# A change to a kernel

A Trainium2 kernel in Tile. Each change is traced through the code before it is run; then its result is given, and at the end why.

## The inputs

From the reference program:

~~~python
D_MODEL = 1024
BATCH = 1
SEQ = 256
DEPTH = 2
MLA_HEADS = 8
MLA_Q_RANK = 512
MLA_KV_RANK = 256
MLA_NOPE = 128
MLA_ROPE = 64
MLA_V = 128
ROPE_THETA = 10000.0
Q_BLOCK = 128
NSA_HEADS = 16
NSA_GROUPS = 4
NSA_DK = 96
NSA_DV = 64
CMP_LEN = 32
CMP_STRIDE = 16
SEL_BLOCK = 64
SEL_TOPN = 16
WINDOW = 512
NSA_Q_BLOCK = 64
N_BRANCH = 3
FORCE = 1e6
REL_BUCKETS = 32
REL_MAX_DIST = 128
D_FF = 2816
N_EXPERTS = 8
TOP_K = 2
D_FF_EXPERT = 3584
MOE_BLOCK = 256
LN_EPS = 1e-5
RMS_EPS = 1e-6
kernel_name = 'hybrid_mla_nsa_deepnorm_moe'
~~~

The reference program's inputs, by name, type and shape:

~~~text
x: float32 [1, 256, 1024]
mla_w_in: float32 [1, 1024, 832]
mla_q_norm: float32 [1, 512]
mla_w_q_up: float32 [1, 512, 1536]
mla_kv_norm: float32 [1, 256]
mla_w_kv_up: float32 [1, 256, 2048]
mla_w_out: float32 [1, 1024, 1024]
nsa_w_in: float32 [1, 1024, 3504]
nsa_cmp_pe_k: float32 [1, 32, 96]
nsa_cmp_w1_k: float32 [1, 32, 96, 96]
nsa_cmp_w2_k: float32 [1, 96, 96]
nsa_cmp_pe_v: float32 [1, 32, 64]
nsa_cmp_w1_v: float32 [1, 32, 64, 64]
nsa_cmp_w2_v: float32 [1, 64, 64]
nsa_w_out: float32 [1, 1024, 1024]
rel_bias: float32 [32, 16]
ffn_w_gate: float32 [1, 1024, 2816]
ffn_w_up: float32 [1, 1024, 2816]
ffn_w_down: float32 [1, 2816, 1024]
moe_w_router: float32 [1, 1024, 8]
moe_w_gate: float32 [1, 8, 1024, 3584]
moe_w_up: float32 [1, 8, 1024, 3584]
moe_w_down: float32 [1, 8, 3584, 1024]
ln_mix_g: float32 [2, 1024]
ln_mix_b: float32 [2, 1024]
ln_ffn_g: float32 [2, 1024]
ln_ffn_b: float32 [2, 1024]
~~~

## The kernel

This version passes the check below. Parts that the changes do not touch are left out, as marked.

~~~python
import math
from collections import deque
from contextlib import ExitStack
import concourse.bass as bass
import concourse.tile as tile
from concourse import mybir
F32 = mybir.dt.float32
F32R = mybir.dt.float32r
I32 = mybir.dt.int32
AF = mybir.ActivationFunctionType
ALU = mybir.AluOpType
AX = mybir.AxisListType
# ... lines 13 to 18 left out
FE = 3584
FF = 2816
NJ = FE // 512
def body(tc, a, out, tap=None, upto=9):
# ... lines 23 to 25 left out
    ctx.enter_context(tc.manual_schedule(engines={mybir.EngineType.PE}))
    man = ctx.enter_context(ExitStack())
    man.enter_context(tc.manual_schedule(engines={mybir.EngineType.DVE, mybir.EngineType.Activation, mybir.EngineType.Pool}))
    cp = ctx.enter_context(tc.tile_pool(name="const", bufs=1))
    st = ctx.enter_context(tc.tile_pool(name="stream", bufs=1))
    xp = ctx.enter_context(tc.tile_pool(name="xs", bufs=1))
# ... lines 32 to 35 left out
    def nm(p):
        uid[0] += 1
        return f"{p}{uid[0]}"
    def f(ap):
        return ap.bitcast(F32)
# ... lines 41 to 47 left out
    def slot(pool_, tag, bufs=1):
        return lambda: pool_.tile([128, 2048], F32, tag=tag, bufs=bufs, name=nm("raw"))
# ... lines 50 to 86 left out
    def split_half(raw, i, own=None, later=False, done=None, n_=None):
# ... lines 88 to 98 left out
        def rest():
            (pool if later == "pool" else dve).tensor_tensor(lo[:, :h], src, f(hi[:, :h]), op=ALU.subtract)
            if done:
                done()
# ... lines 103 to 109 left out
        def w(k, c0=0, c1=None):
            return tuple(t[:, k % (na // 2), c0:nb if c1 is None else c1] for t in parts[k // (na // 2)])
# ... lines 112 to 121 left out
    plan, chunks, halves, ring, nload, last_in = [], {}, deque(), deque(), [0], {}
# ... lines 123 to 130 left out
    def add(key, src, shape, uses, own=None, auto=True, where="raw"):
# ... lines 132 to 140 left out
        chunks[key] = c
        halves.extend([(c, 0), (c, 1)])
    def fetch(c):
        assert all(z.whole[1] for z in c.prev), c.key
        c.raw = load(c.src, c.shape, c.where)
# ... lines 146 to 153 left out
    def pump(n=1, later=False):
        for _ in range(n):
            if not halves:
                return
            c, i = halves[0]
            if c.raw is None or c.blocked:
                return
            if c.own is None:
                if not free:
                    if ring[0][0].uses[ring[0][1]] > 0:
                        return
                    free.append(ring.popleft()[2])
                    if len(free) + len(ring) > ring_n[0]:
                        given.append(free.pop())
                        continue
                n_ = free.popleft()
                ring.append((c, i, n_))
            elif i == 0:
                c.own = c.own()
            halves.popleft()
            def done(c=c, i=i):
                c.whole[i] = True
                loads()
            c.parts[i] = split_half(c.raw, i, c.own, later, done, None if c.own else n_)
# ... lines 178 to 180 left out
        def w(k, c0=0, c1=None):
            i = k // (na // 2)
            while c.parts[i] is None:
                m = len(halves)
                pump()
                assert len(halves) < m, (key, k, halves[0][0].key, ring[0][0].key if ring else None)
            if not c.whole[i]:
                flush()
            c.uses[i] -= 1
            assert c.uses[i] >= 0, key
            return tuple(t[:, k % (na // 2), c0:nb if c1 is None else c1] for t in c.parts[i])
        return w
    ring_n, given = [HL], []
    auto = [True]
    def mm3(o, l, r, first, last):
        lh, ll = l
        rh, rl = r
        pe.matmul(o, lh, rh, start=first, stop=False)
        pe.matmul(o, lh, rl, start=False, stop=False)
        pe.matmul(o, ll, rh, start=False, stop=last)
        if auto[0]:
            pump()
    def sl(pair, *ix):
        return pair[0][ix], pair[1][ix]
    def now(thunks):
        for th in thunks:
            th()
    fq = deque()
    def fill(n):
        for _ in range(min(n, len(fq))):
            fq.popleft()()
    C = cp.tile([128, a["consts"].shape[1]], F32, name="consts")
    sp.dma_start(C[:, 0:128], a["consts"][:, 0:128])
    x0 = xp.tile([128, 2, D], F32, tag="xna", bufs=1, name="x0")
# ... lines 215 to 225 left out
    def own_x():
        return [xp.tile([128, 2048], F32R, tag=z, bufs=1, name=nm("wox")) for z in ("xTh", "xTl")]
# ... lines 228 to 230 left out
        return [xo.tile([128, 2048], F32R, tag="xe", bufs=2, name=nm("woe")) for _ in range(2)]
    def own_m():
        return [ep.tile([128, 2048], F32R, tag=z, bufs=1, name=nm("wom")) for z in ("y", "s2")]
# ... lines 234 to 239 left out
    for kp in range(4):
        add(("mo", kp), *rows(a["mla_w_out"][0], kp), 4, own_x if kp == 1 else None)
    def add_gu(i, own=None):
        for q, w in (("g", wg), ("u", wu)):
            add((q, i), w[:, :, i * 256:(i + 1) * 256], (8, 256), 8, own if q == "g" else None)
    def add_d(i, own=None):
        add(("d", i), *rows(a["ffn_w_down"][0], i), 4, own)
# ... lines 247 to 253 left out
    add(("vs",), wn[:, :, 2560:2816], (8, 256), 8)
    for i in range(2):
        add(("vg", i), wn[:, 4 * i:4 * i + 4, 3200:3504], (4, 304), 4, None if i else own_e)
# ... lines 257 to 259 left out
    cols = [(k, c, c0 + 128 * c) for k, c0, n in cols for c in range(n)]
    for i in range(0, len(cols), 2):
        for j, (k, c, c0) in enumerate(cols[i:i + 2]):
            ctile[k, c] = i // 2, j
        add(("ct", i // 2), [wn[:, :, c0:c0 + 128] for _, _, c0 in cols[i:i + 2]], (16, 128), 8)
    if len(cols) % 2:
        c = plan[-1]
        c.uses[1], c.whole[1] = 0, True
        halves.pop()
    for kp in range(4):
        add(("no", kp), *rows(a["nsa_w_out"][0], kp), 4, own_x if kp == 1 else None,
            where=["xnb", "lng", "raw", "raw"][kp])
    def moe_src(key):
        k, e, j, i = key[:4]
        if k == "md":
            if key[4:]:
# ... lines 276 to 279 left out
        v = a["moe_w_gate" if k == "mg" else "moe_w_up"][0, e].rearrange("(k p) n -> p k n", p=128)
        return v[:, 4 * i:4 * i + 4, j * 512:(j + 1) * 512], (4, 512)
    def moe_keys():
        prev = None
        for e in range(E):
            for j in range(NJ):
                for k in ("mg", "mu"):
                    yield from ((k, e, j, i) for i in range(2))
                if prev:
                    yield from (("md", *prev, i) for i in range(2))
                prev = e, j
        yield from (("md", *prev, i, 1) for i in range(2))
    first = [["four"] * 2] * 4 + ["raw"] * 5 + ["s1", "xe", "xTh", "xTl", "xna", "xe", "s2", "x3Tl", ["whi", "wlo"]]
    then = ["raw"] * 5 + ["s1", "xTh", "xTl", "xna", "s2", "x3Tl", ["whi", "wlo"]]
    keys = list(moe_keys())
    seq = first + then * 4 + (then + ["x3Th"]) * 30
    for n, key in enumerate(keys):
# ... lines 297 to 299 left out
        add(key, *moe_src(key), 4 if n < 4 else 2, own_m if n == 0 else None, auto=n >= len(first), where=where)
# ... lines 301 to 307 left out
    ident = off["ident"]
    trim = off["tri"]
    utri = off["utri"]
    iota = off["iota"]
# ... lines 312 to 322 left out
    def bc_load(g, b, p=None, tag="lng"):
        t = (p or xp).tile([128, 2, D], F32, tag=tag, bufs=1, name=nm("lng"))
# ... lines 325 to 327 left out
    def new_xT():
        return (xp.tile([128, 8, 256], F32R, tag="xTh", bufs=1, name=nm("xTh")),
                xp.tile([128, 8, 256], F32R, tag="xTl", bufs=1, name=nm("xTl")))
    def evac2(hi, lo, src, hv=None):
        act.copy(hi, src)
        dve.tensor_tensor(lo, src, f(hi), op=ALU.subtract)
    def transpose_x(xn, xT, t, kk, bank=None):
        p = (bank or pT)()
        for i in range(4):
            k = 4 * kk + i
            pe.transpose(p[:, i * 128:(i + 1) * 128], xn[:, t, k * 128:(k + 1) * 128], ident)
        evac2(*(z[:, 4 * kk:4 * kk + 4, t * 128:(t + 1) * 128] for z in xT), p.rearrange("p (k n) -> p k n", k=4))
    def rpow(o, i):
        pool.tensor_tensor(o, i, nhalf.to_broadcast(list(i.shape)) if i.shape[-1] > 1 else nhalf, op=ALU.pow)
    H = [slice(0, 512), slice(512, 1024)]
    def ln_sums():
        return xp.tile([128, 16], F32, tag="lnst", bufs=2, name=nm("lnst"))
    def ln_scr():
        return xp.tile([128, 512], F32, tag="lnsc", bufs=1, name=nm("lnsc"))
    def ln_square(sm, r, hf, scr):
        if hf == 0:
            dve.tensor_scalar(sm[:, 2:3], sm[:, 0:1], -2.0 / D, None, op0=ALU.mult)
        act.activation(scr, r[:, H[hf]], AF.Square, bias=sm[:, 2:3], accum_out=sm[:, 3 + hf:4 + hf])
    def ln_mean(sm):
        dve.tensor_scalar(sm[:, 5:6], sm[:, 0:1], sm[:, 1:2], -1.0 / D, op0=ALU.add, op1=ALU.mult)
        act.activation(sm[:, 6:7], sm[:, 5:6], AF.Square, bias=sm[:, 2:3], scale=-1.0)
    def ln_rstd(sm):
        dve.tensor_scalar(sm[:, 7:8], sm[:, 3:4], sm[:, 4:5], 1.0 / D, op0=ALU.add, op1=ALU.mult)
        dve.tensor_scalar(sm[:, 7:8], sm[:, 7:8], sm[:, 6:7], LN_EPS, op0=ALU.subtract, op1=ALU.add)
        rpow(sm[:, 8:9], sm[:, 7:8])
    def ln_gain(sm, r, z, g, hf):
        dve.scalar_tensor_tensor(z[:, H[hf]], r[:, H[hf]], sm[:, 5:6], g[:, H[hf]], op0=ALU.add, op1=ALU.mult)
    def ln_out(sm, z, b, hf):
        dve.scalar_tensor_tensor(z[:, H[hf]], z[:, H[hf]], sm[:, 8:9], b[:, H[hf]], op0=ALU.mult, op1=ALU.add)
    def ln_tile(xr, hsrc, xn, t, g, b):
        r = xn[:, t, :]
        sm = ln_sums()
        def s1():
            scr = ln_scr()
            for i, c in enumerate(H):
                dve.scalar_tensor_tensor(r[:, c], xr[:, t, c], ALPHA, hsrc[i], op0=ALU.mult, op1=ALU.add,
# ... lines 369 to 382 left out
    for kk in range(2):
        for t in range(2):
            transpose_x(x0, xT, t, kk, pT if kk else pA)
        pump(1)
# ... lines 387 to 392 left out
    def latent(j, k):
        o = krp[:64, :256] if j == 6 else lat[j][:, :256]
        mm3(o, get("win", k // 2)(k % 2, j * 128, min(j * 128 + 128, 832)), sl(xT, slice(None), k), k == 0, k == 7)
# ... lines 396 to 398 left out
    pump(2)
    auto[0] = False
    p = pT()
    pe.transpose(p[:, :6], gn, ident[:6, :6])
    dve.tensor_copy(gq, p[:, :6])
    for j in (6, 0, 1, 2, 3, 4, 5):
        for k in (6, 7):
            latent(j, k)
        if j == 6:
            act.copy(krl, krp[:64, :256])
# ... lines 409 to 412 left out
        dve.scalar_tensor_tensor(lT[1][:, j, :], p, gq[:, j:j + 1], f(lT[0][:, j, :]), op0=ALU.mult, op1=ALU.subtract)
        j0 = 4 * (j // 4)
        if j > j0:
            dve.tensor_tensor(sq[:, j0, :], sq[:, j0, :], sq[:, j, :], op=ALU.add)
    pump(3)
# ... lines 418 to 423 left out
    def q_rope(t):
        p = pA()
        for k in range(4):
            mm3(p, sl(lT, slice(None), k, slice(t * 128, t * 128 + 128)), get("qr")(k), k == 0, k == 3)
        pqr.append(p)
    def q_heads(c):
        def go(i2):
            p = pA()
            for i in range(2):
                for k in range(4):
                    mm3(p[:, i * 256:(i + 1) * 256], get("q", c)(k, (2 * i2 + i) * 128, (2 * i2 + i) * 128 + 128),
                        sl(lT, slice(None), k), k == 0, k == 3)
            return p, 4 * c + 2 * i2
        def put(p, h0):
            dve.tensor_tensor(qn[:, h0:h0 + 2, :], p.rearrange("p (i n) -> p i n", i=2),
                              rbc[:, 0, None, :].to_broadcast([128, 2, 256]), op=ALU.mult)
# ... lines 440 to 443 left out
    def rope_k():
# ... lines 445 to 447 left out
        dve.tensor_tensor(tm[:, :, 0, :], krv[:, :, 1, :], nsin, op=ALU.mult)
        dve.tensor_tensor(tm[:, :, 1, :], krv[:, :, 0, :], sin, op=ALU.mult)
        for t in range(2):
            dve.tensor_tensor(kc_[:, t], krv[:, t], cos[:, t, None, :].to_broadcast([128, 2, 32]), op=ALU.mult)
        for c in range(2):
            dve.tensor_tensor(kr2[:, :, c, :], kc_.rearrange("p t h n -> p t (h n)"),
                              tm.rearrange("p t h n -> p t (h n)"), op=ALU.add)
    def rope_kT():
        p = pT()
        for t in range(2):
            pe.transpose(p[:, t * 128:(t + 1) * 128], kr2[:, t].rearrange("p c n -> p (c n)"), ident)
        act.copy(krT, p[:, :256])
    rt = {}
    def rope_q(t):
# ... lines 462 to 465 left out
        dve.tensor_tensor(t1.rearrange("p (h n) -> p h n", h=16), qr[:, t, :].rearrange("p (h n) -> p h n", h=16),
                          cos[:, t, None, :].to_broadcast([128, 16, 32]), op=ALU.mult)
        dve.tensor_tensor(t2v[:, :, 0, :], qv[:, :, 1, :], nsin[:, t, None, :].to_broadcast([128, 8, 32]), op=ALU.mult)
        dve.tensor_tensor(t2v[:, :, 1, :], qv[:, :, 0, :], sin[:, t, None, :].to_broadcast([128, 8, 32]), op=ALU.mult)
        dve.tensor_tensor(t1, t1, t2, op=ALU.add)
        rt[t] = t1
    def rope_qT(t):
        p = pT()
        for c in range(4):
            pe.transpose(p[:, c * 128:(c + 1) * 128], rt[t][:, c * 128:(c + 1) * 128], ident)
        act.copy(qrT[:, :, t * 128:(t + 1) * 128], p.rearrange("p (c n) -> p c n", c=4))
    def kv_heads(c):
        def keys(hp):
            p = pA()
            for i in range(2):
                for k in range(2):
                    mm3(p[:, i * 256:(i + 1) * 256], get("kv", c)(k, (2 * hp + i) * 256, (2 * hp + i) * 256 + 128),
                        sl(lT, slice(None), 4 + k), k == 0, k == 1)
            h0 = 4 * c + 2 * hp
            dve.tensor_tensor(kn[:, h0:h0 + 2, :], p.rearrange("p (i n) -> p i n", i=2),
                              rbc[:, 1, None, :].to_broadcast([128, 2, 256]), op=ALU.mult)
        def vals(t):
            p = pA()
            for k in range(2):
                mm3(p.rearrange("p (i n) -> p i n", i=4), sl(lT, slice(None), 4 + k, slice(t * 128, t * 128 + 128)),
# ... lines 491 to 499 left out
    for q, (n, s2) in enumerate(((512.0, 192.0), (256.0, 1.0))):
        dve.tensor_scalar(rnat[:, q, :], psn[:, 2 * q:2 * q + 2], s2 / n, s2 * RMS_EPS, op0=ALU.mult, op1=ALU.add)
# ... lines 502 to 504 left out
    for t in range(2):
        pe.transpose(p[:, t * 64:(t + 1) * 64], krl[:, t * 128:(t + 1) * 128], ident[:64, :64])
    act.copy(kr, p[:, :128].rearrange("p (t n) -> p t n", t=2))
# ... lines 508 to 513 left out
    for q in range(2):
        for t in range(2):
            dve.tensor_scalar(dg[:, q, t, :], ident, rnat[:, q, t:t + 1], None, op0=ALU.mult)
    go, put = q_heads(0)
    pump(2)
# ... lines 519 to 522 left out
    act.copy(rbc, p.rearrange("p (q n) -> p q n", q=2))
    pq.append(go(1))
# ... lines 525 to 532 left out
    pump(2)
# ... lines 534 to 537 left out
    pump(2)
    g_ln, b_ln = bc_load(a["ln_mix_g"][0], a["ln_mix_b"][0])
    oT = tuple(xo.tile([128, 8, 256], F32R, tag="xe", bufs=2, name=nm("oT")) for _ in range(2))
    x1 = xp.tile([128, 2, D], F32, tag="xnb", bufs=1, name="x1")
    aS = {}
    BL = ((0, 0, 128), (1, 128, 256))
    def att_s(h0):
        ps = [pB(), pB()]
        for t, c0, nk in BL:
            for i, p in enumerate(ps):
                pe.matmul(p[:, c0:c0 + nk], qn[:, h0 + i, t * 128:t * 128 + 128], kn[:, h0 + i, :nk], start=True, stop=False)
            for i, p in enumerate(ps):
                c = slice(64 * i, 64 * i + 64)
                pe.matmul(p[:, c0:c0 + nk], qrT[c, h0 // 2, t * 128:t * 128 + 128], krT[c, :nk], start=False, stop=True)
        for i, p in enumerate(ps):
            sm_ = mp.tile([128, 384], F32, tag="s", bufs=3, name=nm("s"))
            nmx = mp.tile([128, 4], F32, tag="nmx", bufs=3, name=nm("nmx"))
            for t, c0, nk in BL:
                dve.tensor_tensor_reduce(sm_[:, c0:c0 + nk], p[:, c0:c0 + nk], trim[:, 256 - nk:], -1.0, 3e38,
                                         ALU.add, ALU.min, nmx[:, t:t + 1])
                act.activation(sm_[:, c0:c0 + nk], sm_[:, c0:c0 + nk], AF.Exp, bias=nmx[:, t:t + 1], scale=-1.0,
                               accum_out=nmx[:, 2 + t:3 + t])
            aS[h0 + i] = sm_, nmx
    def att_d(h):
# ... lines 562 to 564 left out
        for t, c0, nk in BL:
            dve.tensor_scalar(sm_[:, c0:c0 + nk], sm_[:, c0:c0 + nk], nmx[:, t:t + 1], None, op0=ALU.mult)
    def att_t(h):
        sm_, _ = aS.pop(h)
        p = pT()
        for b in range(3):
            pe.transpose(p[:, b * 128:(b + 1) * 128], sm_[:, b * 128:(b + 1) * 128], ident)
        pt_ = mp.tile([128, 384], F32, tag="pt", bufs=2, name=nm("ptT"))
        act.copy(pt_, p[:, :384])
        aS[h, 1] = pt_
    def att_v(h):
# ... lines 576 to 579 left out
        evac2(oT[0][:, h, :], oT[1][:, h, :], p[:, :256])
    def accum(acc, t, w, lhs, kp, nk, kks=(0, 1)):
        if acc[t] is None:
            acc[t] = [pA(), pA()]
        for kk in kks:
            k = 2 * kp + kk
            for hf in range(2):
                mm3(acc[t][hf], lhs(k, t * 128, t * 128 + 128), w(kk, hf * 512, hf * 512 + 512), k == 0, k == nk - 1)
    acc = [None, None]
    def cut(pair):
        return lambda k, c0, c1: (pair[0][:, k, c0:c1], pair[1][:, k, c0:c1])
    def wo(t, kp, kks=(0, 1)):
        accum(acc, t, get("mo", kp), cut(oT), kp, 8, kks)
    chunks["mo", 1].blocked = False
# ... lines 594 to 599 left out
    for h in range(8):
# ... lines 601 to 605 left out
        pump(2)
# ... lines 607 to 618 left out
    fp = fl.enter_context(tc.tile_pool(name="ffn", bufs=1))
    chunks["g", 0].blocked = chunks["g", 1].blocked = False
    wo(1, 1, (1,))
    pump(2)
    wo(0, 3)
    L = [ln_tile(x0, acc[t], x1, t, g_ln, b_ln) for t in range(2)]
    now(L[0])
    wo(1, 2)
    pump(2, 'pool')
# ... lines 628 to 641 left out
    pump(1)
    now(L[1][2:])
    pump(1)
# ... lines 645 to 648 left out
    def nat(q, i, t, ks=range(8)):
        if (i, t) not in pn:
            pn[i, t] = pB() if i == 0 else pA()
        c0 = 256 * (q == "u")
        for k in ks:
            mm3(pn[i, t][:, c0:c0 + 256], sl(xT, slice(None), k, slice(t * 128, t * 128 + 128)), get(q, i)(k),
                k == 0, k == 7)
    hn = {}
    def nat_h(i, t):
        p = pn.pop((i, t))
        sg = fp.tile([128, 256], F32, tag="sg", bufs=2, name=nm("sg"))
        hn[i, t] = fp.tile([128, 256], F32, tag="hh0", bufs=4, name=nm("hh"))
        act.activation(sg, p[:, :256], AF.Silu)
        dve.tensor_tensor(hn[i, t], sg, p[:, 256:], op=ALU.mult)
    def nat_T(i):
        hT = h_tiles()
        for t in range(2):
            p = pT()
            for c in range(2):
                pe.transpose(p[:, c * 128:(c + 1) * 128], hn[i, t][:, c * 128:(c + 1) * 128], ident)
            evac2(*(z[:, :, t * 128:(t + 1) * 128] for z in hT), p[:, :256].rearrange("p (c n) -> p c n", c=2))
        return hT
# ... lines 671 to 679 left out
    auto[0] = True
# ... lines 681 to 695 left out
    def ffn_gu(i):
        hT = h_tiles()
        pp = [(pT if i % 2 else pB)() for _ in range(2)]
        for q in range(2):
            for c in range(2):
                for k in range(8):
                    mm3(pp[c][:, q * 256:(q + 1) * 256], get("gu"[q], i)(k, c * 128, c * 128 + 128),
                        sl(xT, slice(None), k), k == 0, k == 7)
        for c in range(2):
            p = pp[c]
            sg = fp.tile([128, 256], F32, tag="sg", bufs=2, name=nm("sg"))
            hh = fp.tile([128, 256], F32, tag="hh", bufs=2, name=nm("hh"))
            act.activation(sg, p[:, :256], AF.Silu)
            dve.tensor_tensor(hh, sg, p[:, 256:], op=ALU.mult)
            evac2(hT[0][:, c, :], hT[1][:, c, :], hh)
        return hT
    acc = [None, None]
    hTs = {}
    def dn(t, i):
        accum(acc, t, get("d", i), lambda k, c0, c1: tuple(z[:, k % 2, c0:c1] for z in hTs[i]), i, FF // 128)
    hTs[0] = nat_T(0)
    for i in range(2, NP):
        if i == NP - 1:
            chunks["d", NP - 3].blocked = chunks["d", NP - 2].blocked = False
            chunks["vg", 0].blocked = False
# ... lines 721 to 723 left out
        if i == 4:
            p = pT()
            pe.matmul(p[:16, :384], rb, ohb, start=True, stop=True)
            act.copy(bv, p[:16, :384])
# ... lines 728 to 731 left out
    x2 = xp.tile([128, 2, D], F32, tag="xna", bufs=1, name="x2")
    auto[0] = False
    dn(0, NP - 2)
    dn(0, NP - 1)
    pump(5)
    L = [ln_tile(x1, acc[t], x2, t, g_ln, b_ln) for t in range(2)]
# ... lines 738 to 741 left out
    def dn_last(kk):
        accum(acc, 1, get("d", NP - 1), lambda k, c0, c1: tuple(z[:, k % 2, c0:c1] for z in hTs[NP - 1]), NP - 1,
              FF // 128, (kk,))
    dn_last(0)
    pump(1)
# ... lines 747 to 757 left out
    tp = ctx.enter_context(tc.tile_pool(name="four", bufs=1))
    def four(dt=F32):
        return tp.tile([128, 1024], dt, tag="four", bufs=4, name=nm("four"))
# ... lines 761 to 766 left out
    def ev(dst, src, scale=None):
        alt[0] ^= 1
        if alt[0]:
            act.activation(dst, src, AF.Copy, scale=1.0 if scale is None else scale)
        elif scale is None:
            dve.tensor_copy(dst, src)
        else:
            dve.tensor_scalar(dst, src, scale, None, op0=ALU.mult)
    def t_tile(key, c, p, ks=range(8)):
        i, j = ctile[key, c]
        for k in ks:
            mm3(p, get("ct", i)(8 * j + k), sl(xT, slice(None), k), k == 0, k == 7)
    def heads_T(key, put, scale=None, eng=None):
        S = {}
        def go(c, q):
# ... lines 782 to 784 left out
            t_tile(key, c, p[:, :256], (2 * q, 2 * q + 1))
            b = 0
            while q == 3 and b < 128:
                h, ro = divmod(c * 128 + b, 96)
                n_ = min(96 - ro, 128 - b, {0: 128, 32: 32, 64: 64, 96: 32}[b], {0: 128, 32: 32, 64: 64}[ro])
                if eng is act or eng is None and c != 1:
# ... lines 791 to 795 left out
    def nat_part(S, t, w, n, ks):
        if t not in S:
            S[t] = pA()
        for k in ks:
            mm3(S[t][:, :n], sl(xT, slice(None), k, slice(t * 128, t * 128 + 128)), w(k), k == 0, k == 7)
    def put_vg(t, p):
        ev(vsw[:, t, 1, :], p[:, :256])
        act.activation(ig[:, t, :], p[:, 256:304], AF.Exp, scale=-1.0)
        dve.tensor_scalar(ig[:, t, :], ig[:, t, :], 1.0, None, op0=ALU.add)
# ... lines 805 to 818 left out
    auto[0] = True
# ... lines 820 to 834 left out
    wr = xp.tile([128, 512], F32, tag="lnsc", bufs=1, name="wr")[:, :64].rearrange("p (k e) -> p k e", k=8)
    pool.dma_start(wr, a["moe_w_router"][0].rearrange("(k p) e -> p k e", p=128))
    act.copy(wrs[:, :, 0:8], wr)
# ... lines 838 to 844 left out
    pe.transpose(p[:96, :32], pe_n[:, :96], ident[:32, :32])
    pe.transpose(p[:64, 32:64], pe_n[:, 96:], ident[:32, :32])
    act.copy(pek, p[:96, :32])
    act.copy(pev, p[:64, 32:64])
    w1k = [four()[:96, :768].rearrange("p (l e) -> p l e", l=8) for _ in range(4)]
# ... lines 850 to 860 left out
    hv = xp.tile([128, 512], F32, tag="lnsc", bufs=1, name="hv")[:64].rearrange("p (g i n) -> p g i n", g=4, i=4)
    pool.memset(hv, 0.0)
    pool.memset(kcmpT, 0.0)
    def cmp_x(srcT, pe_t, dd, nc_):
        nl_ = 32 // nc_
        X = ce.tile([128, nl_, 4, 15], F32, name=nm("X"))
        for c in range(nc_):
            for g in range(4):
                base = srcT[:, g, :]
                win = bass.AP(tensor=base.tensor, offset=base.offset + c, ap=[base.ap[0], [nc_, nl_], [16, 15]])
                dve.tensor_tensor(X[c * dd:(c + 1) * dd, :, g, :], win,
                                  pe_t[:, c::nc_, None].to_broadcast([dd, nl_, 15]), op=ALU.add)
        return X
    def cmp_hidden(X, w1, dd, nc_, dst):
# ... lines 875 to 882 left out
        act.copy(h, p[:dd, :60])
        dve.tensor_tensor(u, h, h, op=ALU.mult)
        dve.tensor_scalar(u, u, 0.044715, 1.0, op0=ALU.mult, op1=ALU.add)
        dve.tensor_tensor(u, u, h, op=ALU.mult)
        act.activation(u, u, AF.Exp, scale=-2.0 * math.sqrt(2.0 / math.pi))
        dve.tensor_scalar(u, u, 1.0, None, op0=ALU.add)
        dve.reciprocal(u, u)
        hv3, uv3 = (z.rearrange("p (g n) -> p g n", g=4) for z in (h, u))
        dve.tensor_tensor(dst, hv3, uv3, op=ALU.mult)
# ... lines 892 to 897 left out
    qg, th = q_group(0)
    now(th)
# ... lines 900 to 908 left out
    act.copy(kcmpT[:, :, :15], p[:96, :60].rearrange("p (g n) -> p g n", g=4))
    T = [four().rearrange("p (h n) -> p h n", h=4) for _ in range(4)]
# ... lines 911 to 925 left out
    def cmp_s(g):
# ... lines 927 to 930 left out
        for t in range(2):
            pv = p[:, 64 * t:64 * t + 64].rearrange("p (h n) -> p h n", h=4)
            nv, j0 = (15, 31) if t else (7, 159)
            dve.tensor_tensor(s[:, t, :, :nv], pv[:, :, :nv], T[g][:, :, j0:j0 + 16 * (nv - 1) + 1:16],
                              op=ALU.add)
# ... lines 936 to 941 left out
    def cmp_d(g):
# ... lines 943 to 946 left out
        for t in range(2):
            dve.tensor_tensor(s[:, t], s[:, t], cmask[:, t, None, :].to_broadcast([128, 4, 16]), op=ALU.mult)
        dve.tensor_reduce(m0, s8, axis=AX.X, op=ALU.add)
        dve.scalar_tensor_tensor(m[:, 0], m[:, 0], 1e-30, igv[:, :, 4 * g:4 * g + 4, 0], op0=ALU.max, op1=ALU.mult)
        dve.reciprocal(m1, m0)
        dve.tensor_tensor(pc.rearrange("p t h n -> p (t h) n")[:, :, :16], s8,
                          m1[:, :, None].to_broadcast([128, 8, 16]), op=ALU.mult)
    def cmp_t(g):
        p = pT()
        for t in range(2):
            pe.transpose(p[:, t * 128:(t + 1) * 128], pc[:, t].rearrange("p h n -> p (h n)"), ident)
        aC[g] = lp.tile([128, 256], F32, tag="pcT", bufs=2, name=nm("pcT"))
        act.copy(aC[g], p[:, :256])
    th = heads_T("kw", lambda h: kswT[:, h, 1, :])
    now(th[:4])
    cmp_mm(0, qg, 0)
    cmp_mm(0, qg, 1)
    now(th[4:6])
# ... lines 965 to 967 left out
    now(th[6:9])
    cmp_d(0)
    now(th[9:])
# ... lines 971 to 973 left out
    for i in range(4):
        act.copy(vcmp[32 * i:32 * i + 32, :, i, :], p[32 * i:32 * i + 32, :256].rearrange("p (g n) -> p g n", g=4))
# ... lines 976 to 978 left out
    def nsa_s(g, i, t, qT):
# ... lines 980 to 984 left out
        m = lp.tile([128, 4], F32, tag="nm", bufs=4, name=nm("nm"))
        for b in range(2):
            c = slice(b * nk, (b + 1) * nk)
            dve.tensor_tensor_reduce(s[:, c], p[:, c], T[g][:, i, 256 - nk:], -1.0, 3e38, ALU.add, ALU.min, m[:, b:b + 1])
            act.activation(s[:, c], s[:, c], AF.Exp, bias=m[:, b:b + 1], scale=-1.0, accum_out=m[:, 2 + b:3 + b])
        return s, m
    def nsa_d(g, i, t, sm):
        s, m = sm
        h, nk = 4 * g + i, 128 * (t + 1)
        dve.scalar_tensor_tensor(m[:, 0:2], m[:, 2:4], 1e-30, igv[:, t, h, 1:3], op0=ALU.max, op1=ALU.mult)
        dve.reciprocal(m[:, 2:4], m[:, 0:2])
        for b in range(2):
            c = slice(b * nk, (b + 1) * nk)
            dve.tensor_scalar(s[:, c], s[:, c], m[:, 2 + b:3 + b], None, op0=ALU.mult)
    def nsa_t(t, sm, eng):
# ... lines 1000 to 1002 left out
        for b in range(nb):
            pe.transpose(p[:, b * 128:(b + 1) * 128], s[:, b * 128:(b + 1) * 128], ident)
        sT = lp.tile([128, 512], F32, tag="sT", bufs=4, name=nm("sT"))
        (dve.tensor_copy if eng is dve else act.copy)(sT[:, :nb * 128], p[:, :nb * 128])
        return sT
    O, late = {}, []
    def nsa_v(g, i, t, sTs):
# ... lines 1010 to 1020 left out
        if i == 3:
            late.append((g, t))
    def nsa_o(g, t):
        k0 = 2 * (g % 2)
        evac2(*(z[:, k0:k0 + 2, t * 128:(t + 1) * 128] for z in oT[g // 2]),
              O.pop((g, t))[:, :256].rearrange("p (c n) -> p c n", c=2))
    def xe_tile():
        return xo.tile([128, 2048], F32R, tag="xe", bufs=2, name=nm("xe"))
    oT = []
    for _ in range(2):
        x = xe_tile()
        oT.append(tuple(z.rearrange("p (c n) -> p c n", c=4) for z in (x[:, :1024], x[:, 1024:])))
    acc = [None, None]
    def wo(t, kp, kks=(0, 1)):
        accum(acc, t, get("no", kp), lambda k, c0, c1: tuple(z[:, k % 4, c0:c1] for z in oT[k // 4]), kp, 8, kks)
    steps = [(g, 2 * c + q, t) for g in range(4) for c in range(2) for t in range(2) for q in range(2)]
    aS, aT = {}, {}
    LS, LT = 2, 4
    NS = len(steps)
    auto[0] = False
    for n in range(NS + LT):
        if n < NS:
            g, i, t = steps[n]
            if n % 8 == 0:
                if g > 0:
                    qg = qn_
                if g < 3:
                    qn_, th = q_group(g + 1)
                    fq.extend(th)
                else:
                    chunks["no", 1].blocked = False
                    fq.extend([lambda t=t, kp=kp, kk=kk: wo(t, kp, (kk,)) for t, kp in ((0, 0), (0, 1), (0, 2))
                               for kk in range(2)])
            aS[n] = nsa_s(g, i, t, qg)
        if 0 <= n - 1 < NS:
            nsa_d(*steps[n - 1], aS[n - 1])
        if n in (0, 1, 5, 8, 11, 15, 16, 18, 19, 20, 21, 23, 24, 25, 26, 27, 28, 30, 31, 32, 33, 34, 35):
            pump(1, True)
        if n == 28:
            g_ln, b_ln = bc_load(a["ln_mix_g"][1], a["ln_mix_b"][1])
        fill((2, 2, 1, 1, 3, 1, 2, 0, 2, 2, 1, 1, 3, 1, 2, 0, 2, 2, 1, 1, 3, 1, 2, 0, 1, 1, 1, 1, 0, 1, 1, 2, 1, 1, 1, 1, 1)[n])
# ... lines 1062 to 1070 left out
        if 0 <= n - LS < NS:
            aT[n - LS] = nsa_t(steps[n - LS][2], aS.pop(n - LS), dve if n in (1, 2, 4, 9, 10, 12, 17, 18, 20, 25, 26, 28, 33, 34, 36) else act)
        while late:
            nsa_o(*late.pop(0))
        if 0 <= n - LT < NS and (n - LT) % 2:
            nsa_v(*steps[n - LT], [aT.pop(n - LT - 1), aT.pop(n - LT)])
        flush()
    fill(99)
# ... lines 1079 to 1081 left out
    pump(2)
# ... lines 1083 to 1086 left out
    ep = el.enter_context(tc.tile_pool(name="moe", bufs=1))
    def pre(q, j, i):
        fetch(chunks["m" + q, 0, j, i])
    def wmoe(*key):
        if any(chunks[key].uses):
            return get(*key)
        return wload(*moe_src(key))
# ... lines 1094 to 1100 left out
    chunks["mg", 0, 0, 0].blocked = False
    pump(1)
    pump(1, "pool")
    pump(1, True)
    wo(0, 3)
    pre("u", 0, 0)
    x3 = xp.tile([128, 2, D], F32, tag="xnb", bufs=1, name="x3")
    x3T = (ep.tile([128, 8, 256], F32R, tag="x3Th", name="x3Th"), ep.tile([128, 8, 256], F32R, tag="x3Tl", name="x3Tl"))
    lg = ep.tile([128, 2, 8], F32, name="lg")
    lgT = ep.tile([16, 256], F32, name="lgT")
    two = ep.tile([16, 8], F32, name="two")
    dve.tensor_tensor(two, ident[:16, 0:8], ident[:16, 8:16], op=ALU.add)
    sel = ep.tile([128, 2, 8], F32, name="sel")
    coef = ep.tile([128, 2, 8], F32, name="coef")
    cs = ep.tile([128, 2, 2], F32, name="cs")
    cmp = [ep.tile([128, 2, 8, 8], F32, name=nm("cmp")) for _ in range(2)]
    posm = ep.tile([128, 2, 8], F32, name="posm")
    L = [ln_tile(x2, acc[t], x3, t, g_ln, b_ln) for t in range(2)]
# ... lines 1119 to 1125 left out
    pump(1, "pool")
# ... lines 1127 to 1131 left out
    pump(1, "pool")
# ... lines 1133 to 1139 left out
        ctx.close()
        return
    def logits():
        p = pT()
        q = p[:16, :256]
        pe.matmul(q, wrs[:, 0, :], x3T[0][:, 0, :], start=True, stop=False)
        for k in range(8):
            pe.matmul(p[:8, :256], wrs[:, k, 0:8], x3T[1][:, k, :], start=False, stop=False)
        for k in range(1, 8):
            pe.matmul(q, wrs[:, k, :], x3T[0][:, k, :], start=False, stop=k == 7)
        act.copy(lgT, q)
    def logits_T():
        p = pT()
        for t in range(2):
            pe.matmul(p[:, t * 8:t * 8 + 8], lgT[:, t * 128:t * 128 + 128], two, start=True, stop=True)
        dve.tensor_copy(lg, p[:, :16].rearrange("p (t e) -> p t e", t=2))
    def choose():
        lj = lg[:, :, None, :].to_broadcast([128, 2, 8, 8])
        le = lg[:, :, :, None].to_broadcast([128, 2, 8, 8])
        c0, c1 = cmp
        dve.tensor_tensor(c0, lj, le, op=ALU.is_equal)
        dve.tensor_tensor(c0, c0, jlt[:, None].to_broadcast([128, 2, 8, 8]), op=ALU.mult)
        dve.tensor_tensor(c1, lj, le, op=ALU.is_gt)
        dve.tensor_tensor(c0, c0, c1, op=ALU.add)
        dve.tensor_reduce(sel, c0, axis=AX.X, op=ALU.add)
        dve.tensor_scalar(sel, sel, 1.5, None, op0=ALU.is_lt)
        dve.tensor_reduce(cs[:, 0], lg, axis=AX.X, op=ALU.max)
        dve.tensor_tensor(coef, lg, cs[:, 0, :, None].to_broadcast([128, 2, 8]), op=ALU.subtract)
        act.activation(coef, coef, AF.Exp)
    def weigh():
        dve.tensor_tensor(coef, coef, sel, op=ALU.mult)
        dve.tensor_reduce(cs[:, 0], coef, axis=AX.X, op=ALU.add)
        dve.reciprocal(cs[:, 1], cs[:, 0])
        dve.tensor_tensor(coef, coef, cs[:, 1, :, None].to_broadcast([128, 2, 8]), op=ALU.mult)
# ... lines 1174 to 1179 stand in the diff
        pe.matmul(p[:, 0:8], utri, sel[:, 0, :], start=True, stop=True)
        pe.matmul(p[:, 8:16], utri, sel[:, 1, :], start=True, stop=False)
        pe.matmul(p[:, 8:16], ones, sel[:, 0, :], start=False, stop=True)
        pe.matmul(p[:, 16:24], ones, sel[:, 0, :], start=True, stop=False)
        pe.matmul(p[:, 16:24], ones, sel[:, 1, :], start=False, stop=True)
        dve.scalar_tensor_tensor(posm, p[:, :16].rearrange("p (t e) -> p t e", t=2), 1.0, sel, op0=ALU.add, op1=ALU.mult)
        dve.tensor_scalar(posm, posm, -1.0, None, op0=ALU.add)
# ... lines 1187 to 1206 stand in the diff
                S["p"] = pT()
            p = S["p"]
            for i in range(i0, i0 + 2):
                k = 4 * kk + i
                for t in range(2):
# ... lines 1212 to 1218 stand in the diff
                pe.transpose(p[:, t * 128:(t + 1) * 128], f(G["oh"][:, t, :]), ident)
            act.copy(G["ohT"], p[:, :256].rearrange("p (t n) -> p t n", t=2))
        return G, [onehot] + [lambda kk=kk, i0=i0: tokens(kk, i0) for kk in range(2) for i0 in (0, 2)] + [onehot_T]
    def hid(pg, pu):
        sh = four()
        sg, hh = sh[:, :512], sh[:, 512:]
        act.activation(sg, pg, AF.Silu)
# ... lines 1226 to 1240 stand in the diff
            for t in range(2):
# ... lines 1242 to 1250 stand in the diff
    def dense_u(t, kh):
        dense(pu[t], t, get("mu", 0, 0, kh), kh)
    hds = []
    def hidden(t):
        hh = hid(pg[t], pu[t])
        hd = four(F32R)
        hds.append((hd[:, :512], hd[:, 512:]))
        evac2(*hds[t], hh)
    if not tap:
        L[1][0]()
    dense_g(0, 0)
    if not tap:
        now(L[1][1:])
    pump(1)
    dense_g(0, 1)
    transpose_x(x3, x3T, 1, 0)
    transpose_x(x3, x3T, 1, 1)
    pump(1)
    pre("u", 2, 1)
    pre("d", 1, 0)
    g_ln, b_ln = bc_load(a["ln_ffn_g"][1], a["ln_ffn_b"][1])
    dense_u(0, 0)
    logits()
    dense_g(1, 0)
    y = ep.tile([128, 2, D], F32, tag="y", name="y")
    pre("d", 1, 1)
    pump(1)
    logits_T()
    choose()
    dense_g(1, 1)
    pump(1)
    slots()
    weigh()
    G0, th = gather(0, 0)
    th[0]()
    dense_u(0, 1)
    scale(0)
    hidden(0)
    scale(1)
    dense_u(1, 0)
    pump(1)
    dense_u(1, 1)
    hidden(1)
    pre("g", 3, 0)
    now(th[1:5])
    pump(1)
    hT0 = hid_G(G0)
    pump(1)
    ring_n[0] -= 1
    th[5]()
    pump(1)
# ... lines 1302 to 1332 stand in the diff
        evac2(*oo, acc[hf])
        return oo
    def scatter(e, oo, ohT, hf, t, sums=None):
        c = slice(hf * 512, hf * 512 + 512)
        p = pT()
        pe.matmul(p, ohT[:, t, :], oo[hf][0], start=True, stop=False)
# ... lines 1339 to 1386 stand in the diff
            for t in range(2):
                scatter(e, oo, G["ohT"], hf, t)
    sums = [ln_sums() for _ in range(2)]
    def n_square(t, hf, scr):
        ln_square(sums[t], y[:, t, :], hf, scr)
    def n_gain(t, hf, z):
        ln_gain(sums[t], y[:, t, :], z[:, t, :], g_ln, hf)
    def n_out(t, hf, z):
        ln_out(sums[t], z[:, t, :], b_ln, hf)
        sp.dma_start(out[0, t * 128:(t + 1) * 128, H[hf]], z[:, t, H[hf]])
    def norm_rest(z):
        n_gain(0, 1, z)
        ln_rstd(sums[0])
        ln_mean(sums[1])
        n_gain(1, 0, z)
        for i in range(2):
            n_out(0, i, z)
        ln_rstd(sums[1])
        n_gain(1, 1, z)
        for i in range(2):
            n_out(1, i, z)
    def norm_tiles():
        return ln_scr(), xp.tile([128, 2, D], F32, tag="xna", bufs=1, name=nm("z"))
    def end(dn, ev_, sc):
        scr, z = norm_tiles()
        dn(0)
        ev_(0)
        fq.extend([lambda: None, lambda: (sc(0, 0, sums), n_square(0, 0, scr)), lambda: sc(0, 1, sums)])
        dn(1)
        ev_(1)
        n_square(1, 0, scr)
        sc(1, 0, sums)
        n_square(0, 1, scr)
        sc(1, 1, sums)
        ln_mean(sums[0])
# ... lines 1422 to 1427 stand in the diff
    man.close()
    free.clear()
    free.extend(z for z in range(HL) if z not in given)
    vmax = nc.values_load(cnti[0:1, 8:9], min_val=0, max_val=256)
    with tc.If(vmax > 128):
        for e in range(E):
            with tc.If(nc.values_load(cnti[0:1, e:e + 1], min_val=0, max_val=256) > 128):
                G, th = gather(e, 128)
                now(th)
                run([(e, 128)], G, None)
        scr, z = norm_tiles()
        for t in range(2):
            for hf in range(2):
                dve.tensor_reduce(sums[t][:, hf:hf + 1], y[:, t, H[hf]], axis=AX.X, op=ALU.add)
                n_square(t, hf, scr)
        ln_mean(sums[0])
        n_gain(0, 0, z)
        norm_rest(z)
    el.close()
    ctx.close()
CONST_COLS = [("ident", 128), ("tri", 256), ("utri", 128), ("iota", 256), ("jlt", 64), ("cmask", 32),
              ("cos", 64), ("sin", 64), ("nsin", 64)]
def constants():
    import numpy as np
    c = {}
    i = np.arange(128)
    c["ident"] = np.eye(128)
    c["tri"] = np.concatenate([np.zeros((128, 128)), np.where(i[None, :] > i[:, None], NEG, 0.0)], 1)
    c["utri"] = (i[:, None] < i[None, :]).astype(np.float64)
    c["iota"] = np.tile(np.arange(256.0), (128, 1))
    e = np.arange(8)
    c["jlt"] = np.tile((e[None, :] < e[:, None]).astype(np.float64).reshape(1, 64), (128, 1))
    n = np.arange(16)
# ... lines 1461 to 1475 left out
    oh = np.zeros((33, 384), np.float32)
    oh[np.where(dist < 0, 32, bk), idx] = 1.0
    return {"consts": np.ascontiguousarray(packed), "bucket": oh}
# ... lines 1479 to 1499 left out
~~~

## The check

Each version is built for the chip and then run in the instruction-level simulator with its race detector on. The run must end, and the outputs must be finite and agree with the reference within bounds. A version can fail by a data race, a semaphore race, a deadlock, NaN or inf, wrong values, a read of memory that it has not written, or a refusal by the build. The simulator fills memory that was never written with NaN and refuses most reads of bytes that still belong to an earlier tile. Tile gives a tile its slot at its first write; tiles of one tag take their slots in the order in which the code first writes them, while other ready work may be reordered; a deadlock over slots is found when the kernel is built.

## Change 1, to the kernel above

~~~diff
--- before.py
+++ after.py
@@ -1174,6 +1174,17 @@
     def scale(t):
         act.activation(y[:, t, :], x3[:, t, :], AF.Copy, scale=ALPHA)
     cnt = ep.tile([128, 10], F32, name="cnt")
+    fold = ep.tile([128, 8], F32, name="fold")
+    upper = ep.tile([128, 128], F32, name="upper")
+    dve.tensor_scalar(upper, iota[:, :128], 64.0, -64.0, op0=ALU.is_ge, op1=ALU.mult)
+    twice = ep.tile([128, 128], F32, name="twice")
+    pool.memset(twice, 0.0)
+    for i in range(2):
+        act.copy(twice[0:64, 64 * i:64 * i + 64], ident[0:64, 0:64])
+    shift = ep.tile([128, 64], F32R, name="shift")
+    act.copy(shift, ident[:, 64:128])
+    low = xp.tile([128, 512], F32R, tag="lnsc", bufs=1, name="low")
+    pool.memset(f(low[0:64]), 0.0)
     cnti = ep.tile([1, 9], I32, name="cnti")
     def slots():
         p = pT()
@@ -1187,20 +1198,25 @@
         dve.tensor_copy(cnt[:, 0:8], p[:, 16:24])
         dve.tensor_reduce(cnt[:, 8:9], cnt[:, 0:8], axis=AX.X, op=ALU.max)
         dve.tensor_copy(cnti, cnt[0:1, 0:9])
+        dve.tensor_scalar(fold, cnt[:, 0:8], 64.5, None, op0=ALU.is_lt)
     def dense(p, t, w, kh):
         for k in range(4):
             kk = 4 * kh + k
             mm3(p, sl(x3T, slice(None), kk, slice(t * 128, t * 128 + 128)), w(k), kk == 0, kk == 7)
     def gather(e, base):
-        G = {}
+        G = {"n": None}
         def onehot():
             oh = ep.tile([128, 2, 128], F32R, tag="oh", bufs=2, name=nm("oh"))
             ohT = ep.tile([128, 2, 128], F32R, tag="ohT", bufs=2, name=nm("ohT"))
+            slot_of = iota[:, base:base + 128]
+            if base == 0:
+                slot_of = ep.tile([128, 128], F32, tag="slot", bufs=1, name=nm("slot"))
+                dve.scalar_tensor_tensor(slot_of, upper, fold[:, e:e + 1], iota[:, :128], op0=ALU.mult, op1=ALU.add)
             for t in range(2):
-                dve.tensor_scalar(oh[:, t, :], iota[:, base:base + 128], posm[:, t, e:e + 1], None, op0=ALU.is_equal)
+                dve.tensor_scalar(oh[:, t, :], slot_of, posm[:, t, e:e + 1], None, op0=ALU.is_equal)
             G["oh"], G["ohT"] = oh, ohT
             x = ep.tile([128, 2048], F32R, tag="x3Th", bufs=1, name=nm("xe")) if (e, base) == (0, 0) else xe_tile()
-            G["xe"] = x[:, :1024].rearrange("p (k n) -> p k n", k=8), x[:, 1024:].rearrange("p (k n) -> p k n", k=8)
+            G["xe"] = x.rearrange("p (k n) -> p k n", k=8)
         S = {}
         def tokens(kk, i0):
             if i0 == 0:
@@ -1212,7 +1228,7 @@
                     pe.matmul(p[:, i * 128:(i + 1) * 128], x3[:, t, k * 128:(k + 1) * 128], f(G["oh"][:, t, :]),
                               start=t == 0, stop=t == 1)
             if i0:
-                evac2(*(z[:, 4 * kk:4 * kk + 4, :] for z in G["xe"]), p.rearrange("p (k n) -> p k n", k=4))
+                evac2(*(G["xe"][:, 4 * kk:4 * kk + 4, q:q + 128] for q in (0, 128)), p.rearrange("p (k n) -> p k n", k=4))
         def onehot_T():
             p = pT()
             for t in range(2):
@@ -1226,15 +1242,24 @@
         dve.tensor_tensor(hh, sg, pu, op=ALU.mult)
         return hh
     def hT_tiles():
-        hT = four(F32R)
-        return hT[:, :512], hT[:, 512:]
-    def hid_T(hh):
+        return four(F32R).rearrange("p (c n) -> p c n", c=4)
+    def hT_evac(p):
+        hT = hT_tiles()
+        evac2(hT[:, :, :128], hT[:, :, 128:], p.rearrange("p (c n) -> p c n", c=4))
+        return hT
+    def hid_T(hh, n):
         p = pT()
-        for c in range(4):
-            pe.transpose(p[:, c * 128:(c + 1) * 128], hh[:, c * 128:(c + 1) * 128], ident)
-        hT = hT_tiles()
-        evac2(hT[0], hT[1], p)
-        return hT
+        def each(m, w):
+            for c in range(4):
+                m(p[:, c * 128:(c + 1) * 128], hh[:, c * 128:(c + 1) * 128], w)
+        if n is None:
+            each(pe.transpose, ident)
+        else:
+            with tc.If(n > 64) as big:
+                each(pe.transpose, ident)
+            with big.Else():
+                each(lambda *z: pe.matmul(*z, start=True, stop=True), twice)
+        return hT_evac(p)
     def hid_G(G):
         p = pT()
         for c in range(4):
@@ -1242,9 +1267,7 @@
                 for q in range(2):
                     pe.matmul(p[:, c * 128:(c + 1) * 128], hds[t][q][:, c * 128:(c + 1) * 128], G["oh"][:, t, :],
                               start=t == 0 and q == 0, stop=t == 1 and q == 1)
-        hT = hT_tiles()
-        evac2(hT[0], hT[1], p)
-        return hT
+        return hT_evac(p)
     pg, pu = [pA(), pA()], [pA(), pA()]
     def dense_g(t, kh):
         dense(pg[t], t, get("mg", 0, 0, kh), kh)
@@ -1302,31 +1325,63 @@
     pre("g", 3, 1)
     loads()
     auto[0] = True
-    def half_ffn(which, e, j, xe, hold=False):
+    counts = nc.values_load_multi_w_load_instructions(cnti[0:1, 0:8], engines=[mybir.EngineType.PE], min_val=0,
+                                                      max_val=256)[1]
+    def passes(n, steps):
+        def three():
+            for o, x, (rh, rl), first, last in steps:
+                mm(o, x[:, 0:128], rh, first, False)
+                mm(o, x[:, 0:128], rl, False, False)
+                mm(o, x[:, 128:256], rh, False, last)
+        def two():
+            for o, x, (rh, rl), first, last in steps:
+                mm(o, x[:, 64:192], rh, first, False)
+                mm(o[:64], x[:, 0:64], rl, False, last)
+        if n is None:
+            three()
+            return
+        with tc.If(n > 64) as big:
+            three()
+        with big.Else():
+            two()
+    def mm(o, l, r, first, last):
+        pe.matmul(o, l, r, start=first, stop=last, skip_group_check=True)
+    def rest(n=4):
+        if auto[0]:
+            pump(n)
+    def half_ffn(which, e, j, G, hold=False, mid=None):
         p = pA()
+        n = G["n"]
         for kh in range(2):
+            if kh and mid:
+                mid()
             w = wmoe(which, e, j, kh)
-            for k in range(4):
-                kk = 4 * kh + k
-                if hold and kk == 3:
-                    auto[0] = False
-                mm3(p, sl(xe, slice(None), kk), w(k), kk == 0, kk == 7)
-                if kk % 2:
-                    fill(1)
+            ws = [w(k) for k in range(4)]
+            passes(n, [(p, G["xe"][:, 4 * kh + k, :], ws[k],
+                        kh == 0 and k == 0, kh == 1 and k == 3) for k in range(4)])
+            if hold:
+                auto[0] = False
+            rest()
+            fill(2)
+        if n is not None:
+            act.copy(low[64:128], p[64:128])
         return p
-    def down(e, j, hT, acc, i):
+    def whole(p, n):
+        if n is not None:
+            with tc.If(n < 65):
+                mm(p[:64], shift, low, False, True)
+    def down(e, j, hT, acc, i, n):
         tail = (e, j) == (E - 1, NJ - 1)
         w = wmoe("md", e, j, i, *[1] * tail)
         if tail:
-            for c in range(4):
-                mm3(acc[i], sl(hT, slice(None), slice(c * 128, c * 128 + 128)), w(c), False, c == 3)
-                fill(1)
+            for c0 in (0, 2):
+                passes(n, [(acc[i], hT[:, c, :], w(c), False, c == 3) for c in (c0, c0 + 1)])
+                fill(2)
             return
-        for kk in range(2):
-            c = 2 * i + kk
-            for hf in range(2):
-                mm3(acc[hf], sl(hT, slice(None), slice(c * 128, c * 128 + 128)),
-                    w(kk, hf * 512, hf * 512 + 512), j == 0 and c == 0, j == NJ - 1 and c == 3)
+        passes(n, [(acc[hf], hT[:, 2 * i + kk, :], w(kk, hf * 512, hf * 512 + 512),
+                    j == 0 and i == 0 and kk == 0, j == NJ - 1 and i == 1 and kk == 1)
+                   for kk in range(2) for hf in range(2)])
+        rest()
     def outs(acc, hf):
         oo = four(F32R)
         oo = oo[:, :512], oo[:, 512:]
@@ -1339,48 +1394,52 @@
         pe.matmul(p, ohT[:, t, :], oo[hf][1], start=False, stop=True)
         dve.scalar_tensor_tensor(y[:, t, c], p, coef[:, t, e:e + 1], y[:, t, c], op0=ALU.mult, op1=ALU.add,
                                  accum_out=sums[t][:, hf:hf + 1] if sums is not None else None)
-    def run(passes, G, prev, end=None):
+    def run(todo, G, prev, end=None):
         pend = None
-        for n, (e, base) in enumerate(passes):
+        for n, (e, base) in enumerate(todo):
             nxt = None
             for j in range(NJ):
                 if prev is not None and prev[:2] == (e, j):
                     continue
-                pg = half_ffn("mg", e, j, G["xe"])
+                pg = half_ffn("mg", e, j, G)
                 if prev is not None:
                     phT = prev[3]()
                 if j == 1 and n > 0:
                     fq.extend([lambda hf=hf, t=t, a=pend: scatter(*a, hf, t) for hf in range(2) for t in range(2)])
-                if j == 3 and n + 1 < len(passes):
-                    nxt, th = gather(*passes[n + 1])
+                if j == 3 and n + 1 < len(todo):
+                    nxt, th = gather(*todo[n + 1])
+                    nxt["n"] = counts[todo[n + 1][0]]
                     th[0]()
                 if j == NJ - 2 and nxt is not None:
                     fq.extend(th[1:])
-                last = n == len(passes) - 1 and j == NJ - 1
-                pu = half_ffn("mu", e, j, G["xe"], last)
-                hh = hid(pg, pu)
+                last = n == len(todo) - 1 and j == NJ - 1
+                pu = half_ffn("mu", e, j, G, last, lambda: whole(pg, G["n"]))
                 auto[0] = bool(halves)
                 if prev is not None:
                     pe_, pj, pG = prev[:3]
                     if pj == 0:
                         acc = [pB(), pB()]
-                    down(pe_, pj, phT, acc, 0)
+                    down(pe_, pj, phT, acc, 0, pG["n"])
                     fill(99)
+                    whole(pu, G["n"])
+                    hh = hid(pg, pu)
                     if last:
-                        hT = hid_T(hh)
-                    down(pe_, pj, phT, acc, 1)
+                        hT = hid_T(hh, G["n"])
+                    down(pe_, pj, phT, acc, 1, pG["n"])
                     if pj == NJ - 1:
                         pend = (pe_, [outs(acc, hf) for hf in range(2)], pG["ohT"])
-                prev = (e, j, G, lambda hh=hh: hid_T(hh))
+                else:
+                    hh = hid(pg, pu)
+                prev = (e, j, G, lambda hh=hh, n=G["n"]: hid_T(hh, n))
             if nxt is not None:
                 G = nxt
         oo = []
         if end is not None:
-            end(lambda hf: down(e, NJ - 1, hT, acc, hf), lambda hf: oo.append(outs(acc, hf)),
+            end(lambda hf: down(e, NJ - 1, hT, acc, hf, G["n"]), lambda hf: oo.append(outs(acc, hf)),
                 lambda hf, t, sums: scatter(e, oo, G["ohT"], hf, t, sums))
             return
         for i in range(2):
-            down(e, NJ - 1, hT, acc, i)
+            down(e, NJ - 1, hT, acc, i, G["n"])
         for hf in range(2):
             oo.append(outs(acc, hf))
         for hf in range(2):
@@ -1422,6 +1481,7 @@
         n_square(1, 1, scr)
         n_gain(0, 0, z)
         norm_rest(z)
+    G0["n"] = counts[0]
     run([(e, 0) for e in range(E)], G0, (0, 0, G0, lambda: hT0), end)
     auto[0] = False
     assert not halves and all(c.uses == [0, 0] for c in plan)
~~~

### Trace

1. Hunks in order.
- H1: new `ep` tiles `fold`, `upper`, `twice`, `shift` (F32R); `low` [128,512] F32R on tag `lnsc` (bufs=1) of `xp`, rows 0:64 zeroed on Pool.
- H2: `fold` from `cnt`; `slot_of` (tag `slot`) for base 0; `xe` viewed [128,8,256].
- H3: `tokens` writes hi to columns 0:128, lo to 128:256.
- H4, H5: `hT` viewed [128,4,256]; `hid_T` under `tc.If(n > 64)`, transposes or matmuls with `twice`.
- H6: `counts` in PE registers; `passes`, `whole`, `half_ffn`, `down` rewritten; `act.copy(low[64:128], p[64:128])`.
- H7: `run` reordered, `whole` calls added.
- H8: `G0["n"] = counts[0]`.

2. Gather layout when n ≤ 64. `fold` is 1 for a count below 64.5. `upper` is -64 on columns 64..127, so `slot_of` is 0..63 twice. `oh` repeats each token in slots s and s+64. In `two()`, `x[:, 64:192]` is hi (slots 64..127) then lo (slots 0..63), so rows 0:64 get hi·rh and rows 64:128 get lo·rh. `x[:, 0:64]` adds hi·rl to rows 0:64. All three products exist; the third still has to be folded down.

3. The fold. `shift = ident[:, 64:128]` gives out[m] = low[64+m], accumulated on `p[:64]` with start false; the earlier matmuls set those bits. `low[0:64]` is multiplied by zero and is memset first, so no NaN enters. In order: the `mg` copy to `low`, then `whole(pg)` as `mid` at kh=1 of `mu`, then the `mu` copy, then `whole(pu)`, then `hid`. Each read precedes the next overwrite in program order. `low` is F32R, so lo·rh is rounded once more, an error on a term that is already small.

4. Down path. With `twice` as the moving operand, out[f,s] = sum over r<64 of hh[r,f]·twice[r,s], which duplicates slots again. `hh` rows 64:128 are finite and meet zero rows. `acc` rows 0:64 hold hi·rh + hi·rl, rows 64:128 hold lo·rh. `ohT` is duplicated, so `scatter` sums both halves: no `whole` is needed there. `hT0` comes from `hid_G(G0)` with the duplicated `oh`, and `pG["n"]` is `counts[0]` by H8. The branch thresholds (`n > 64`, `n < 65`, `is_lt 64.5`) agree. For n > 64, `fold` is 0 and `three()` equals `mm3`.

5. Accumulation flags. `half_ffn`: start at kh=0,k=0 on a 128-row matmul, clearing all four quadrants. `down`: start at j=0,i=0,kk=0 for each `hf`, on separate `pB` tiles. The tail call starts nothing, as before. Chunk use: `ws` calls `w(k)` four times per kh, two per half, matching `uses` 2; `down` calls `w` four times per chunk. The counts match.

6. Overflow pass. `gather(e, 128)` has `G["n"] = None` and uses `iota`. The `else: hh = hid(pg, pu)` covers `prev is None`; `whole` does nothing. This path is arithmetically unchanged.

7. Who shares tag `lnsc`? `ln_scr`, `wr`, `hv` and now `low`, all `bufs=1`: one slot. Tiles of the tag take the slot at first write, in code order, and the next can take it only when every access to the holder is done.

8. Order of first writes around H1. `low` is first written by `pool.memset(f(low[0:64]), 0.0)` at old line 1176. `L[0]` runs in left-out lines 1119 to 1139, before that. `L[1][0]()` is called later, under `if not tap:` just before `dense_g(0, 0)`. It is the first thunk of `ln_tile`; the printed `s1` begins `scr = ln_scr()`. The thunk list and the write to `scr` stand in left-out lines 369 to 382; the printed `ln_square` writes its `scr` argument by `act.activation(scr, ...)`. So the code order is `low`, then this `scr`.

9. Can `low` be released before that `scr` is needed? `low` is written and read in every `half_ffn` and `whole` of `run`, through expert 7. Those depend on `counts`, loaded from `cnti`, which comes from `slots()`, from `sel`, from `logits()`, from `x3T` columns 128:256, from `transpose_x(x3, x3T, 1, ...)`, from `x3[:, 1]`. That tile is finished by `L[1][1:]`, whose `ln_rstd` reads `sm[:, 3:5]`, the `accum_out` of the Square that writes `scr`. The chain closes: `scr` waits for `low`'s slot, `low`'s release waits for `run`, and `run` waits for the Square into `scr`. ScalarE is also under `manual_schedule`, so the Square stands ahead of every `act.copy(low[64:128], ...)` in its queue. No schedule resolves this.

10. A second cycle on the same tag, from printed lines alone. `end` begins `scr, z = norm_tiles()`, a new `lnsc` tile. By then the last `whole(pu)` of (7,6) has been issued and `down` does not touch `low`. This one is therefore not a cycle: `low` is dead before `n_square(0, 0, scr)`. Only the cycle of step 9 stands.

11. Does the `tap` branch avoid step 9? `tap=None` by default, so `if not tap` runs `L[1][0]()` after H1. With `tap` set the function appears to return at line 1140, which is not the checked path.

12. Operand legality. Pool writes `twice` and `low` in SBUF only. `low` is memset through an F32 view and read as F32R by a matmul; the Trainium skill does not say whether the build accepts that, so a refusal remains possible. `act.copy(low[64:128], p[64:128])` keeps partitions aligned. `pe.matmul(p, hh, twice)` has two F32 operands and 128 columns. The two SBUF inputs of the `slot_of` instruction both start at partition 0.

13. Space. Per partition the new tiles cost 32 + 512 + 512 + 256 + 512 = 1824 bytes; `low` reuses a 2048-byte slot. The total cannot be formed from the printed lines. PSUM gains no tile.

14. Control flow. `tc.If` blocks contain only PE work and `counts` sit on PE. The `get` calls that may `pump` or `flush` are evaluated as arguments, outside the `If`. `whole(pu)` writes the bank after ScalarE's read of rows 64:128, and depends on it through `low`.

15. Weighing. The arithmetic, flags and use counts close. A refusal for space or for the F32 memset of an F32R tile is merely possible. The forecast is a deadlock over the single `lnsc` slot.

Verdict before the run: it deadlocks (chance of passing: 7 in 100).

### Result

The version deadlocked.

~~~text
DeadlockException: Deadlock detected!
Tile raw869_5710 (needed by I-5711, InstDMACopy from kernel.py::78) is waiting for a slot of tag 's1' of pool 'moe' (bufs=1); all of that tag's slots are held by raw777_5078.
Tile raw815_5332 (needed by I-5333, InstDMACopy from kernel.py::78) is waiting for a slot of tag 's2' of pool 'moe' (bufs=1); all of that tag's slots are held by wom779_5081.
Tile lnsc804_5221 (needed by I-5224, InstActivation from kernel.py::350) is waiting for a slot of tag 'lnsc' of pool 'xs' (bufs=1); all of that tag's slots are held by low_5214.
Tile raw830_5440 (needed by I-5441, InstDMACopy from kernel.py::78) is waiting for a slot of tag 'x3Tl' of pool 'moe' (bufs=1); all of that tag's slots are held by x3Tl_5107.
Tile raw835_5468 (needed by I-5469, InstDMACopy from kernel.py::78) is waiting for a slot of tag 'raw' of pool 'stream' (bufs=5); all of that tag's slots are held by raw772_5068, raw773_5070, raw774_5072, raw775_5074, raw776_5076.
Tile raw881_5778 (needed by I-5779, InstDMACopy from kernel.py::78) is waiting for a slot of tag 'xTh' of pool 'xs' (bufs=1); all of that tag's slots are held by raw790_5150.
Tile raw887_5810 (needed by I-5811, InstDMACopy from kernel.py::78) is waiting for a slot of tag 'xTl' of pool 'xs' (bufs=1); all of that tag's slots are held by raw791_5152.
Tile raw892_5841 (needed by I-5842, InstDMACopy from kernel.py::78) is waiting for a slot of tag 'xna' of pool 'xs' (bufs=1); all of that tag's slots are held by raw811_5282.
If the tiles on a line above must be live at the same time, raise bufs= for their tag or give some of them another tag.
  line 1556, in kernel: with tile.TileContext(nc) as tc:
~~~

## Trying a fix

Steps 8 and 9 found this fault. In the message lnsc804_5221, needed by I-5224 (InstActivation, kernel.py::350), waits on `lnsc`, bufs=1, held by low_5214. The other waits are likely its backlog. The repair is to first write `low` after `now(L[1][1:])`; no other printed tile repeats the slip.

~~~diff
--- before.py
+++ after.py
@@ -1184,6 +1184,4 @@
     shift = ep.tile([128, 64], F32R, name="shift")
     act.copy(shift, ident[:, 64:128])
-    low = xp.tile([128, 512], F32R, tag="lnsc", bufs=1, name="low")
-    pool.memset(f(low[0:64]), 0.0)
     cnti = ep.tile([1, 9], I32, name="cnti")
     def slots():
@@ -1326,4 +1324,6 @@
     loads()
     auto[0] = True
+    low = xp.tile([128, 512], F32R, tag="lnsc", bufs=1, name="low")
+    pool.memset(f(low[0:64]), 0.0)
     counts = nc.values_load_multi_w_load_instructions(cnti[0:1, 0:8], engines=[mybir.EngineType.PE], min_val=0,
                                                       max_val=256)[1]
~~~

Both layer-norm scratch tiles now precede `low`, and its last use in `whole(pu)` precedes the first Square of `end`, so the one slot passes on in order. No bytes are added. What may have been hidden is the F32 memset of an F32R tile, or weight halves counted as used by `ws` before their matmuls are issued. Neither is shown to fail, so a pass is more likely than not. Chance of passing: 70 in 100.

The patched version passed the check.

The run confirms that moving `low` and its memset removes the deadlock, and that the build takes the F32 memset and the new tiles; the patched version was not run on a chip. The patch cures the fault and gives up no part of the change. The backlog was a guess, as was the place of the first scratch tile, since `L[0]` runs in left-out lines. `ws` and the lists in `down` still lower `uses` before the matmuls are issued, a place to mend.

## Why change 1 failed

The deciding rule comes from the check: a tile gets its slot at its first write, and tiles of one tag are first written in code order. On a `bufs=1` tag, therefore, no read or write of a tile may depend, through any chain, on the first write of the next tile of that tag.

Before the change no printed `lnsc` tile lived across `L[1][0]()`: `wr` and `hv` are written earlier, and nothing printed reads them after it.

On a chip. The build stops while the instructions are being ordered, so no program exists and nothing reaches a chip.

The trace in hindsight. Steps 8 and 9 decided it. They rested on left-out lines for `scr` being the Square's target, and the message bears that out.

Step 11 is false in "return at line 1140": `# ... lines 1133 to 1139 left out` is followed by `ctx.close()` at 1140 and `return` at 1141. That step also guessed the guarding condition.

The patched version keeps the F32 memset of `low` and the same new tiles, so the build refuses neither: the doubts of steps 12 and 13 are settled for the build.

Step 5 is right that the use counts match, but it did not ask when they fall. `ws` and the lists in `down` call `w` before the matmuls that read those weights are issued, so `uses` can reach 0 while the reads are still to come, and `pump` frees a ring slot on that test. The patched version passed with this order, so it does no harm under the present schedule of pumps; nothing in the printed code guards it if that schedule changes.

To carry over. When a change puts a tile on an existing `bufs=1` tag, list every tile of that tag in the order the code first writes them, deferred thunks at their call site. Check for each tile in that list that no read or write of it depends, through any chain, on a later one.
